# A change to a kernel

A Trainium2 kernel in Tile. Each change is traced through the code before it is run; then its result is given, and at the end why.

## The inputs

From the reference program:

~~~python
D_MODEL = 1024
BATCH = 1
SEQ = 512
DEPTH = 2
HEAD_DIM = 64
BLOCK = 128
ROPE_THETA = 10000.0
EPS = 1e-6
A_HEADS = 8
IDX_HEADS = 4
IDX_DIM = 64
TOPK_MAX = 256
B_Q_HEADS = 8
B_KV_HEADS = 2
WINDOW = 128
C_HEADS = 8
A_WIDTH = A_HEADS * HEAD_DIM
B_WIDTH = B_Q_HEADS * HEAD_DIM
B_KV_WIDTH = B_KV_HEADS * HEAD_DIM
C_WIDTH = C_HEADS * HEAD_DIM
SPLIT_SIZES = (
    A_WIDTH, A_WIDTH, A_WIDTH, A_WIDTH,
    IDX_HEADS * IDX_DIM, IDX_DIM, IDX_HEADS,
    B_WIDTH, B_KV_WIDTH, B_KV_WIDTH, B_WIDTH,
    C_WIDTH, C_WIDTH, C_WIDTH, C_WIDTH,
    D_MODEL, D_MODEL, D_MODEL,
)
D_IN = int(sum(SPLIT_SIZES))
SPLIT_OFFSETS = [int(o) for o in np.cumsum(SPLIT_SIZES)[:-1]]
kernel_name = "hybrid_dsa_swa_stickbreak_gated_trunk"
_drawn_inputs = setup_inputs
def setup_inputs(seed: int = 0) -> dict:
    key = jax.random.key(seed)
    ks = jax.random.split(key, 13)
    f32 = jnp.float32
    def nrm(k, shape, scale):
        return jax.random.normal(k, shape, dtype=f32) * scale
    return {
        "x": nrm(ks[0], (BATCH, SEQ, D_MODEL), 1.0),
        "c": nrm(ks[1], (BATCH, D_MODEL), 1.0),
        "norm_g": 1.0 + nrm(ks[2], (DEPTH, D_MODEL), 0.02),
        "w_ada": nrm(ks[3], (DEPTH, D_MODEL, 3 * D_MODEL), 0.2 * D_MODEL ** -0.5),
        "b_ada": nrm(ks[4], (DEPTH, 3 * D_MODEL), 0.02),
        "w_in": nrm(ks[5], (DEPTH, D_MODEL, D_IN), D_MODEL ** -0.5),
        "sinks": nrm(ks[6], (DEPTH, B_Q_HEADS), 0.5),
        "w_br_a": nrm(ks[7], (DEPTH, A_WIDTH, D_MODEL), A_WIDTH ** -0.5),
        "w_br_b": nrm(ks[8], (DEPTH, B_WIDTH, D_MODEL), B_WIDTH ** -0.5),
        "w_br_c": nrm(ks[9], (DEPTH, C_WIDTH, D_MODEL), C_WIDTH ** -0.5),
        "w_out": nrm(ks[10], (DEPTH, D_MODEL, D_MODEL), D_MODEL ** -0.5),
        "final_g": 1.0 + nrm(ks[11], (D_MODEL,), 0.02),
    }
def setup_inputs(seed=0):
    import zlib
    import numpy as np
    out = dict(_drawn_inputs(seed))
    spreads = {}
    factors = {'norm_g': 8.0,
     'b_ada': 7.485,
     'sinks': 8.0,
     'w_br_a': 4.045,
     'w_br_b': 4.171,
     'final_g': 2.827}
    for name, (base, spread) in spreads.items():
        noise = np.random.default_rng([zlib.crc32(name.encode()), seed]).standard_normal(out[name].shape)
        drawn = base * np.exp(spread * noise) if base else spread * noise
        out[name] = __import__('jax').numpy.asarray(drawn.astype(out[name].dtype))
    for name, factor in factors.items():
        out[name] = (out[name] * factor).astype(out[name].dtype)
    return out
~~~

## The kernel

This version passes the check below. Parts that the changes do not touch are left out, as marked.

~~~python
import heapq
from contextlib import ExitStack
import numpy as np
import concourse.bass as bass
import concourse.tile as tile
from concourse import mybir
from concourse._compat import with_exitstack
import concourse._compat as _compat
def _quiet(msg, *args, **kwargs):
    pass
_compat.warn_once_per_call_stack = _quiet
_compat.log.warn_once_per_call_stack = _quiet
# ... lines 13 to 21 left out
OP = mybir.AluOpType
D = 1024
S = 512
P = 128
# ... lines 26 to 33 left out
SPACE = {"c0": 865, "c1": 7720, "c2": 1802, "a0": 1361, "a1": 13022, "a2": 500, "b0": 2448, "b1": 10119, "b2": 1676, "ag": 12129, "as": 6930, "t": 2422}
# ... lines 35 to 38 left out
NAMES = ("aq", "ak", "av", "ag", "iq", "ik", "iw", "bq", "bk", "bv", "bg", "cq", "ck", "cv", "cg", "ma", "mb", "mc")
OFFS = dict(zip(NAMES, np.cumsum((0,) + SIZES)[:-1].tolist()))
def _cols(name, lo, n):
    return list(range(OFFS[name] + lo, OFFS[name] + lo + n))
FIRST = (
# ... lines 44 to 52 left out
TILES = (
    [("cg2", _cols("cg", 256, 128)), ("cg3", _cols("cg", 384, 128)), ("bk", _cols("bk", 0, 128))]
# ... lines 55 to 57 left out
TIDX = {n: i for i, (n, _) in enumerate(TILES)}
# ... lines 59 to 62 left out
class Weave:
    def __init__(self):
        self.items = []
        self.now = 0.0
        self.events = set()
    def run(self, streams):
        live = [[g, 0.0, None] for g in streams]
        while live:
            done = False
            for st in live:
                if st[1] > self.now:
                    continue
                if st[2] is not None:
                    if not (st[2]() if callable(st[2]) else st[2] in self.events):
                        continue
# ... lines 78 to 87 left out
                elif kind == "need":
                    st[2] = item[1]
                elif kind == "set":
                    self.events.add(item[1])
                else:
                    self.items.append(item[2:])
# ... lines 94 to 100 left out
def by_tile(wv, *gens):
# ... lines 102 to 104 left out
    while live:
        s = next((s for s in live if ready(s)), None)
        if s is None:
            yield need(lambda: any(ready(s) for s in live))
            continue
# ... lines 110 to 112 left out
        except StopIteration:
            live.remove(s)
            continue
        if isinstance(item, list):
            for it in item:
                yield it
        elif item[0] == "need":
# ... lines 120 to 124 left out
class View:
    def __init__(self, tile_, ops, at, dtype):
        self.tile, self.ops, self.at, self.dtype = tile_, ops, at, dtype
# ... lines 128 to 133 left out
    def rearrange(self, how, a):
        assert how == "p (a b) -> p a b"
        n, w = self.at.shape
        at = np.lib.stride_tricks.as_strided(self.at, (n, a, w // a), (self.at.strides[0], self.at.strides[1] * (w // a), self.at.strides[1]))
# ... lines 138 to 140 left out
    def to_broadcast(self, shape):
        return self._with(np.broadcast_to(self.at, shape), self.dtype, "to_broadcast", shape)
    @property
    def shape(self):
        return self.at.shape
    def real(self):
        ap = self.tile.real()
        for name, arg, *more in self.ops:
            ap = ap.rearrange(arg, a=more[0]) if more else getattr(ap, name)(arg)
        return ap
    def region(self):
        whole = self.tile.at
        p0, f0 = divmod(self.at.__array_interface__["data"][0] - whole.__array_interface__["data"][0], whole.shape[1])
        free = list(zip(self.at.strides[1:], self.at.shape[1:]))
        lo = f0 + sum(min(0, s * (n - 1)) for s, n in free)
        hi = f0 + sum(max(0, s * (n - 1)) for s, n in free) + 1
        return p0, p0 + self.at.shape[0], lo, hi
class Place:
    def __init__(self, pool, shape, dtype, ap=None):
        self.pool, self.shape, self.dtype, self.ap = pool, tuple(shape), dtype, ap
        n = 1
        for d in shape[1:]:
            n *= d
        self.at = np.empty((shape[0], n), np.uint8)
# ... lines 165 to 168 left out
    def real(self):
        if self.ap is None:
            self.ap = self.pool.make(self.shape, self.dtype, self.slot)
        return self.ap
    def view(self):
        return View(self, (), self.at.reshape(self.shape), self.dtype)
class Places:
    def __init__(self, name, pool, n):
        self.name, self.pool, self.fixed = name, pool, not n
        self.tiles = []
    def make(self, shape, dtype, slot):
        return self.pool.tile(list(shape), dtype, name=self.name, tag=f"{self.name}_{slot}", bufs=1)
class Instr:
    __slots__ = ("i", "alts", "writes", "reads", "preds", "succs", "left", "est", "tiles", "start", "end", "prio", "bound", "engine", "taken", "hold")
class Way:
    __slots__ = ("op", "args", "kw", "cost", "lag", "mode", "port")
class Recorder:
    PIPE = 0.17
    CROSS = 0.055
    ROUNDS = 5
    def __init__(self, tc, nc, psum, sbuf):
        self.tc, self.nc, self.psum, self.sbuf = tc, nc, psum, sbuf
        self.classes = {}
        self.list = []
        self.real = {"PE": nc.tensor, "ACT": nc.scalar, "DVE": nc.vector, "POOL": nc.gpsimd, "SP": nc.sync}
    def fixed(self, ap):
        return Place(Places("fixed", None, 0), ap.shape, ap.dtype, ap).view()
    def tile(self, tag, shape, dtype=F32):
        if tag not in self.classes:
            self.classes[tag] = Places(tag, self.psum if tag[:3] == "ps_" else self.sbuf, SLOTS.get(tag, 1))
        c = self.classes[tag]
        c.tiles.append(Place(c, shape, dtype))
        return c.tiles[-1].view()
    def engine(self, name):
        rec = self
        class Engine:
            def __getattr__(self, op):
                return lambda *a, **kw: rec.add({name: (op, a, kw)})
        return Engine()
    def add(self, ways):
# ... lines 209 to 215 stand in the diff
        for views, w in ((x.reads, False), (x.writes, True)):
            for v in views:
                t, r = v.tile, v.region()
                if op == "matmul" and w and kw["start"]:
                    r = (r[0], r[1], 0, S)
                keep = []
                for (j, r2, w2) in t.seen:
                    over = r[0] < r2[1] and r2[0] < r[1] and r[2] < r2[3] and r2[2] < r[3]
                    if over and j is not x and (w or w2):
                        x.preds[j.i] = j
                    if not (w and over and r[0] <= r2[0] and r2[1] <= r[1] and r[2] <= r2[2] and r2[3] <= r[3] and j is not x):
                        keep.append((j, r2, w2))
                t.seen = keep + [(x, r, w)]
        x.tiles = list({id(v.tile): v.tile for v in x.reads + x.writes if not v.tile.pool.fixed}.values())
        for j in x.preds.values():
            j.succs.append(x)
        x.alts = {}
        for e, (op, args, kw) in ways.items():
            x.alts[e] = self.price(x, e, op, args, kw)
        x.prio = x.i
        self.list.append(x)
    def price(self, x, engine, op, args, kw):
        y = Way()
        y.op, y.args, y.kw, y.mode, y.port = op, args, kw, None, False
        o = x.writes[0] if x.writes else None
        if op == "preload_act_table_set":
            y.cost = y.lag = 1.3
            return y
        if op == "dma_start":
            n = 1
            for d in (o or x.reads[0]).shape:
                n *= d
            y.cost, y.lag, y.mode = 0.35 if engine == "SP" else 0.1, n * 4 / 365e3, "dma"
            return y
        n = 1
        for d in o.shape[1:]:
# ... lines 252 to 258 stand in the diff
                c, y.mode = 4 * n / 2.4e3 / 2 + 0.03, "c"
                y.cost, y.lag = c, 2 * c + self.PIPE
            else:
                rhs, y.mode = args[2], "m"
                c = 4 * n / 2.4e3 + 0.01 if rhs.dtype == F32 else 0.06 if rhs.dtype == BF16 else 0.4375e-3 * n + 0.007
                y.cost, y.lag = c, c + self.PIPE
            return y
        accum = "accum_out" in kw
        if engine == "ACT":
            b = 0.1 if isinstance(kw.get("bias"), View) or isinstance(kw.get("scale"), View) else 0.0
            c = 0.2 + 0.82e-3 * n + (b if not accum else 0.08) - (0.03 if from_psum else 0)
        elif engine == "DVE":
            y.port = not from_psum and op not in ("max", "match_replace", "memset", "reciprocal")
            if op == "tensor_tensor_scan":
                c = 1.21
            elif op == "max":
                c = 0.15 + 1.05e-3 * args[1].shape[-1]
            elif op == "match_replace":
                c = 0.145 + 1.05e-3 * args[2].shape[-1]
            elif n <= 16:
                c = 0.2 + (0.1 if accum else 0)
            elif op == "tensor_tensor_reduce":
                c = 0.147 + 1.05e-3 * n
            elif from_psum:
                c = 0.147 + 1.05e-3 * n + (0.08 if accum else 0)
            elif op in ("tensor_scalar", "tensor_copy"):
                c = 0.2 + 0.45e-3 * n if op == "tensor_scalar" else 0.15 + 0.5e-3 * n
            elif op == "memset":
# ... lines 287 to 289 left out
        else:
# ... lines 291 to 293 left out
            elif op == "tensor_copy":
                c = 0.2 + 0.82e-3 * n
            elif op == "tensor_scalar":
# ... lines 297 to 299 left out
        y.cost = y.lag = c
        return y
    def forward(self):
        E = {e: {"free": 0.0, "mode": None, "ready": {}, "pend": []} for e in self.real}
        port = dma_free = 0.0
        waiting = {}
        for x in self.list:
            x.left, x.est, x.bound, x.taken = len(x.preds), 0.0, len(x.tiles), False
            for t in x.tiles:
                waiting.setdefault(id(t), []).append(x)
# ... lines 310 to 318 left out
        def give(c):
            while c.given < len(c.tiles) and c.free:
                t = c.tiles[c.given]
                c.given += 1
                if not t.users:
                    continue
# ... lines 325 to 330 left out
        for x in self.list:
# ... lines 332 to 336 left out
        while len(out) < len(self.list):
            best = None
            for name, e in E.items():
                free, pend, ready = e["free"], e["pend"], e["ready"]
                while pend and pend[0][0] <= free + 1e-9:
                    i = heapq.heappop(pend)[1]
                    ready[i] = self.list[i]
                mine = None
                for i in list(ready):
                    x = ready[i]
                    if x.taken:
                        del ready[i]
                        continue
                    y = x.alts[name]
                    at = max(free, port) if y.port else free
                    if len(x.alts) > 1 and self.elsewhere(x, name, at, E, port):
                        continue
# ... lines 354 to 356 left out
                if mine is None or mine[0] > free + 1e-9:
                    while pend and self.list[pend[0][1]].taken:
                        heapq.heappop(pend)
                    if pend:
                        est, i = pend[0]
                        x = self.list[i]
                        at = max(est, port) if x.alts[name].port else est
                        key = (at, x.prio, i)
                        if (mine is None or key < mine) and not (len(x.alts) > 1 and self.elsewhere(x, name, at, E, port)):
                            mine = key
                        elif mine is None:
                            mine = None
                if mine is not None:
                    asked = max(free, self.list[mine[2]].est)
                    if best is None or (mine[0], asked, mine) < best[:3]:
                        best = (mine[0], asked, mine, name)
            assert best is not None, "no instruction may go"
            (at, _, i), name = best[2:]
            e, x = E[name], self.list[i]
            y = x.alts[name]
            x.taken, x.engine = True, name
            e["ready"].pop(i, None)
# ... lines 379 to 385 stand in the diff
            if y.port:
                port = at + hold
            if y.mode == "dma":
                x.end = dma_free = max(at + 1.9, dma_free) + y.lag
            else:
                x.end = at + y.lag + (hold - y.cost)
            out.append(x)
            for s in x.succs:
                s.est = max(s.est, x.end + self.between(x, s))
                s.left -= 1
                offer(s)
            for t in x.tiles:
                t.users -= 1
                t.done = max(t.done, x.end + self.CROSS)
                if t.users == 0:
# ... lines 401 to 403 left out
    def between(self, x, s):
        if x.engine == "PE" and "PE" in s.alts:
            return x.start - x.end
        return 0.0 if list(s.alts) == [x.engine] and x.alts[x.engine].mode != "dma" else self.CROSS
    def elsewhere(self, x, name, at, E, port):
        end = at + x.alts[name].cost
        for o, y in x.alts.items():
            if o != name:
                t = max(E[o]["free"], at, port if y.port else 0.0) + y.cost
# ... lines 413 to 415 left out
    def latest(self, end, out):
        late = {x.i: end - x.hold for x in out}
        after, first = {}, {}
        for x in out:
            for t in x.tiles:
                first.setdefault(id(t), x)
        nxt = {}
        for x in out:
            for t in x.tiles:
                if first[id(t)] is x and t.before is not None:
                    nxt[id(t.before)] = x
        for x in reversed(out):
# ... lines 428 to 431 left out
            if x.engine in after:
                v = min(v, late[after[x.engine]] - x.hold)
# ... lines 434 to 437 left out
            after[x.engine] = x.i
        return late
    def order(self):
        best = None
        for n in range(self.ROUNDS):
            end, out = self.forward()
            if best is None or end < best[0]:
                best = (end, [(x, x.engine) for x in out], [(t, t.slot) for c in self.classes.values() for t in c.tiles])
            late = self.latest(end, out)
            for x in self.list:
                x.prio = late[x.i]
        for t, slot in best[2]:
            t.slot = slot
        return best[1]
    def emit(self, order):
        def real(v):
            return v.real() if isinstance(v, View) else v
# ... lines 455 to 460 stand in the diff
    return ("op", cost, fn, [c + (phase[0],) for c in chunks])
def wait(ns):
    return ("wait", ns)
def need(e):
    return ("need", e)
def put(e):
    return ("set", e)
@with_exitstack
def trunk(ctx, tc, xT, vecs, w_ss, w_gt, w_first, w_t, w_v, w_br, w_o, rope, consts, out):
    nc = tc.nc
    const = ctx.enter_context(tc.tile_pool(name="const", bufs=1))
    sb = ctx.enter_context(tc.tile_pool(name="sb", bufs=1))
    ps = ctx.enter_context(tc.tile_pool(name="ps", bufs=1, space=bass.MemoryType.PSUM))
    dram = ctx.enter_context(tc.tile_pool(name="dram", bufs=1, space=bass.MemoryType.DRAM))
    rec = Recorder(tc, nc, ps, sb)
    PE, ACT, DVE, POOL, SP = (rec.engine(e) for e in ("PE", "ACT", "DVE", "POOL", "SP"))
    def fixed(name, shape, dt=F32):
        return rec.fixed(const.tile(shape, dt, name=name))
    def zbank():
        return rec.tile("ps_z", [P, S])
    def sbank():
        return rec.tile("ps_s", [P, S])
    def ybank():
        return rec.tile("ps_s", [P, S])
    def t512(tag, bufs=None, dt=F32):
# ... lines 486 to 491 stand in the diff
    def cast(out, x, scale=None):
        if scale is None:
            ways = {"ACT": ("copy", (out, x), {}), "DVE": ("tensor_copy", (), dict(out=out, in_=x))}
            if not in_psum(x):
                ways["POOL"] = ("tensor_copy", (), dict(out=out, in_=x))
        else:
            ways = {"ACT": ("activation", (out, x, AF.Copy), dict(scale=scale)), "DVE": ("tensor_scalar", (out, x, scale, None), dict(op0=OP.mult))}
        rec.add(ways)
    def both(out, a, b, op_):
        how = ("tensor_tensor", (), dict(out=out, in0=a, in1=b, op=op_))
        rec.add({"DVE": how} if in_psum(a, b) else {"POOL": how, "DVE": how})
    def fill(out, v):
        rec.add({"POOL": ("memset", (out, v), {}), "DVE": ("memset", (out, v), {})})
    def sq_(out, x):
        how = ("tensor_tensor", (), dict(out=out, in0=x, in1=x, op=OP.mult))
        rec.add({"ACT": ("activation", (out, x, AF.Square), {}), "DVE": how, "POOL": how})
    ACT.preload_act_table_set("natural_log_exp_and_others")
    small = fixed("small", [P, 16 + 40 * L + P], F32)
# ... lines 510 to 516 left out
    nones = fixed("nones", [P, P], F32R)
    DVE.memset(f(nones), -1.0)
    epst = fixed("epst", [P, 1], F32)
    DVE.memset(epst, EPS)
    cs = fixed("cs", [P, 8], F32)
    csr = fixed("csr", [P, D], F32)
    sk8 = fixed("sk8", [P, 8 * L], F32)
    class Chunks:
# ... lines 525 to 530 left out
        def load(self, upto):
            while self.nload < min(upto + 1, len(self.seq)):
# ... lines 533 to 536 left out
                n = src.shape[1]
                t = rec.tile("wstage", [P, S], F32)
# ... lines 539 to 541 left out
        def do_split(self, upto):
            while self.nsplit < min(upto + 1, len(self.seq)):
# ... lines 544 to 546 left out
                if not self.seq[i][1]:
                    t, n = self.raw.pop(i)
                    h = rec.tile("whi", [P, S], F32R)
                    lo = rec.tile("wlo", [P, S], F32R)
                    cast(h[:, :n], t[:, :n])
                    both(lo[:, :n], t[:, :n], f(h[:, :n]), OP.subtract)
                    self.split[i] = (h, lo)
                    self.used.add(i)
                self.nsplit += 1
        def ahead(self, i, first):
            self.load(i + self.LD)
            self.do_split(min(i + self.LS, first + 3))
            self.load(i + self.LD)
        def get(self, i):
            if self.seq[i][1]:
                self.used.add(i)
                return self.raw.pop(i)[0]
            return self.split.pop(i)
    st = {}
    mods = [fixed(f"mods{l}", [P, 24], F32) for l in range(L)]
    amul = [fixed(f"amul{l}", [P, 8], F32) for l in range(L)]
    def dot(l, m, q, w, o):
        DVE.scalar_tensor_tensor(w, w, 1.0, csr[:, S * (q % 2):S * (q % 2) + S], op0=OP.mult, op1=OP.mult, accum_out=o[:, q:q + 1])
        if q % 2:
            DVE.tensor_scalar(mods[l][:, m:m + 1], o[:, q - 1:q], o[:, q:q + 1], b_ada[l][:, m:m + 1], op0=OP.add, op1=OP.add)
    def ada_step(l, j, q, w):
# ... lines 573 to 575 left out
        if q == 3:
            DVE.scalar_tensor_tensor(amul[l][:, j:j + 1], mods[l][:, 8 + j:9 + j], 1.0, g_sb[l][:, j:j + 1], op0=OP.add, op1=OP.mult)
    def ada_ss(l, j, q):
        return op(0, lambda w: ada_step(l, j, q, w), (w_ss[l, j, q], True))
    def ada_load(j):
        st["wada", j] = [rec.tile("Y", [P, 2 * S], F32) for _ in range(2)]
        for i in range(2):
            SP.dma_start(st["wada", j][i].rearrange("p (a b) -> p a b", a=2), w_ss[0, j, 2 * i:2 * i + 2].rearrange("q p s -> p q s"))
    def ada_first(j):
        o = rec.tile("dot", [P, 4], F32)
        for i in range(2):
            w, m = st["wada", j][i], 8 * i + j
            DVE.scalar_tensor_tensor(w, w, 1.0, csr, op0=OP.mult, op1=OP.mult, accum_out=o[:, i:i + 1])
            DVE.tensor_tensor(out=mods[0][:, m:m + 1], in0=o[:, i:i + 1], in1=b_ada[0][:, m:m + 1], op=OP.add)
        DVE.scalar_tensor_tensor(amul[0][:, j:j + 1], mods[0][:, 8 + j:9 + j], 1.0, g_sb[0][:, j:j + 1], op0=OP.add, op1=OP.mult)
# ... lines 591 to 596 left out
    FULL, HALVES = slice(0, S), (slice(0, S // 2), slice(S // 2, S))
    def square(k, xk, cs_):
# ... lines 599 to 601 left out
        else:
# ... lines 603 to 606 left out
            else:
                both(st["sq"][:, cs_], st["sq"][:, cs_], t, OP.add)
    def rstd(cs_):
# ... lines 610 to 612 left out
        mm(p, f(nones), st["sq"][:, cs_], True, False)
        mm(p, f(nones), st["sq7"], False)
# ... lines 615 to 620 left out
    def make_u(l, k, xk, cs_=FULL):
# ... lines 622 to 626 left out
        for o in (st["uh"][k][:, cs_], t):
            rec.add({"ACT": ("activation", (o, xk[:, cs_], AF.Identity), dict(scale=sc, bias=sh)),
                     "DVE": ("tensor_scalar", (o, xk[:, cs_], sc, sh), dict(op0=OP.mult, op1=OP.add))})
        both(st["ul"][k][:, cs_], t, f(st["uh"][k][:, cs_]), OP.subtract)
    def sigmoid_from(z, s=None):
# ... lines 632 to 634 left out
        rec.add({"DVE": how, "POOL": how})
# ... lines 636 to 643 left out
        st[name] = g
    def m_evac(z, name):
        st[name] = sigmoid_from(z, t512("sm", 2))
    def rope_evac(z):
        zs, m2, zc = t512("zs"), t512("m2"), t512("zc")
        cast(zs, z)
# ... lines 650 to 652 left out
        both(m2, m2, sin_t, OP.mult)
        both(zc, zc, m2, OP.add)
        return zc
    H0, H1 = slice(0, 64), slice(64, 128)
    def key_and_value(z):
        zs, m2, zc = t512("zs"), t512("m2"), t512("zc")
        cast(zs, z)
        cast(zc[H0], z[H0])
        SP.dma_start(zc[H1], zs[H0])
        for a, b in ((0, 32), (32, 0), (64, 32), (96, 0)):
            SP.dma_start(m2[a:a + 32], zs[b:b + 32])
        both(zc, zc, cos_t, OP.mult)
        both(m2, m2, sin_t, OP.mult)
        both(zc, zc, m2, OP.add)
        tb = sbank()
        for t in range(4):
            PE.transpose(tb[:, 128 * t:128 * t + 128], zs[:, 128 * t:128 * t + 128], ident)
        v = st["vb"] = rec.tile("vb", [P, 4, P], F32)
        cast(v[:, :, 64:128], tb.rearrange("p (a b) -> p a b", a=4)[:, :, 64:128])
        return zc
    def stack_q(r, scale=None, sbuf=True):
        q = rec.tile("Q", [P, 2, S], F32R)
        for e, (a, b) in enumerate(((H0, H1), (H1, H0))):
            if scale is None:
                cast(q[a, e], r[a])
                both(q[b, e], r[a], f(q[a, e]), OP.subtract)
            else:
                cast(q[a, e], r[a], scale)
                DVE.scalar_tensor_tensor(q[b, e], r[a], scale, f(q[a, e]), op0=OP.mult, op1=OP.subtract)
# ... lines 682 to 691 stand in the diff
        st["nk"] += 1
# ... lines 693 to 699 stand in the diff
        if kind in ("ag", "bg", "cg"):
            gate_evac(z, name)
        elif kind in ("ma", "mb", "mc"):
            m_evac(z, name)
        elif kind == "cq":
            st[name] = stack_q(z, 0.125, sbuf=False)
        elif kind == "ck":
            st[name] = stack_k(z, sbuf=False)
        elif kind in ("aq", "bq", "iq"):
            st[name] = stack_q(rope_evac(z))
        elif kind == "ak":
            st[name] = stack_k(rope_evac(z))
        elif name == "ik":
            r = key_and_value(z)
            kh, kl = st["ki"] = new_kh(), rec.tile("KI", [P, S], F32R)
            cast(kh[:, 0], r)
            both(kl, r, f(kh[:, 0]), OP.subtract)
        elif name == "bk":
            r = rope_evac(z)
            kh, kl = st["kb"] = new_kh(), new_kh()
            for kv, (a, b) in enumerate(((H0, H1), (H1, H0))):
                cast(kh[a, kv], r[a])
                cast(kh[b, kv], f(kh[a, kv]))
                both(kl[a, kv], r[a], f(kh[a, kv]), OP.subtract)
                both(kl[b, kv], r[a], f(kh[a, kv]), OP.subtract)
    def ttile(l, name):
        def half(h):
            def fn(w):
# ... lines 728 to 731 left out
                for i in range(4):
                    k = 4 * h + i
                    wh, wl = hi[:, 128 * i:128 * i + 128], lo[:, 128 * i:128 * i + 128]
                    mm(z, wh, st["uh"][k], k == 0, False)
                    mm(z, wh, st["ul"][k], False, False)
                    mm(z, wl, st["uh"][k], False, k == 7)
# ... lines 738 to 741 left out
    def first_phase(l):
        def prep():
            s4 = [sbank() for _ in range(4)]
            st["first"] = [zbank(), zbank(), sbank(), sbank(), sbank(), sbank(), zbank()]
        yield op(0, prep)
        def mms(k, w, cs_):
            fb = st["first"]
            for i in range(NF):
# ... lines 750 to 752 left out
                mm(z, hi[:, c], uh, k == 0 and cs_.start == 0, False)
                mm(z, hi[:, c], ul, False, False)
                mm(z, lo[:, c], uh, False, k == 7)
# ... lines 756 to 787 left out
    def v_phase(l):
        def prep():
            st["vc"] = rec.tile("vc", [P, 4, S], F32)
            st["va"] = rec.tile("va", [P, 4, S], F32)
# ... lines 792 to 794 left out
        for g in range(3):
            n, o = VGRP[g], VOFF[g]
            for k in range(KT):
                def fn(w, g=g, k=k, n=n, o=o):
# ... lines 799 to 801 left out
                    for t in range(4):
                        z = st["vps"][t]
                        ts = slice(128 * t, 128 * t + 128)
                        mm(z[:, :n], st["uh"][k][:, ts], hi[:, :n], k == 0, False)
                        mm(z[:, :n], st["uh"][k][:, ts], lo[:, :n], False, False)
                        mm(z[:, :n], st["ul"][k][:, ts], hi[:, :n], False, k == 7)
                        if k == 7:
                            for name, a, b, sc in dests:
                                a0, b0 = max(a, o), min(b, o + n)
                                if a0 < b0:
# ... lines 812 to 815 left out
                                    else:
                                        cast(dst, src)
                yield op(1930, fn, (w_v[l, g, k][:, :n], False))
    def indexer():
        def dots(i, h):
            W = 128 * (i + 1)
            def fn():
# ... lines 823 to 825 left out
                kh, kl = st["ki"]
                ts = slice(128 * i, 128 * i + 128)
                mm(p[:, :W], q[:, e, ts], kh[:, 0, :W], True)
                mm(p[:, :W], q[:, e, ts], kl[:, :W], False)
                r = t512("e", 2)
                rec.add({"ACT": ("activation", (r[:, :W], p[:, :W], AF.Relu), {}), "DVE": ("tensor_scalar", (r[:, :W], p[:, :W], 0.0, None), dict(op0=OP.max))})
                if h == 0:
                    st["score", i] = rec.tile(f"score{i}", [P, W], F32)
                s = st["score", i]
                acc = tri0[:, 384 - 128 * i:512] if h == 0 else s
                DVE.scalar_tensor_tensor(s, r[:, :W], st["iw"][:, i, h:h + 1], acc, op0=OP.mult, op1=OP.add)
            return op(2 * W / 2.4, fn)
# ... lines 838 to 844 left out
    def hold_topk(y):
        POOL.tensor_copy(out=m8_tile()[:, 0:1], in_=f(y[:, 0:1]))
    def topk():
        yield need("idx")
        for i in (1, 2, 3):
            for n in range(TOPK // 8):
                def fn(i=i):
                    s = st["score", i]
                    m8 = m8_tile()
                    DVE.max(m8, s)
                    DVE.match_replace(s, m8, s, LOW)
                yield op(0, fn)
                yield wait(SPACE["t"])
            def fin(i=i):
                s = st["score", i]
                DVE.tensor_scalar(s, s, -2.0e38, NEG, op0=OP.is_gt, op1=OP.mult)
            yield op(0, fin)
        yield put("topk")
    def finish_pair(b, p, y):
        t = t512("e", 2)
        DVE.tensor_tensor(out=t, in0=y, in1=st.pop(f"{b}g{p}"), op=OP.mult)
        y2 = rec.tile("Y", [P, 2 * S], F32R)
        yh, yl = y2[:, :S], y2[:, S:]
        cast(yh, t)
        both(yl, t, f(yh), OP.subtract)
# ... lines 870 to 875 stand in the diff
            kh, kl = st[f"ck{p}"]
            zb, pt = [None] * 5, [None] * 5
            for i in (3, 2, 0, 1):
                ts, W = slice(128 * i, 128 * i + 128), 128 * i + 128
                o, first = [None] * 2, [False] * 2
                for e in range(2):
                    bk, c0 = apos(e, i)
                    if zb[bk] is None:
                        zb[bk], first[e] = sbank(), True
                    o[e] = zb[bk][:, c0:c0 + W]
# ... lines 886 to 894 stand in the diff
                u32 = mybir.dt.uint32
                rec.add({"ACT": ("activation", (t, z, AF.Abs), {}),
                         "DVE": ("tensor_scalar", (t.bitcast(u32), z.bitcast(u32), 0x7FFFFFFF, None), dict(op0=OP.bitwise_and))})
                ACT.activation(t, t, AF.Exp, scale=-1.0)
                ACT.activation(t, t, AF.Ln, bias=1.0)
                DVE.scalar_tensor_tensor(t, z, 0.0, t, op0=OP.min, op1=OP.subtract)
                fill(t[:, 511:512], BIG)
                back = t[:, 0:511][:, ::-1]
                DVE.tensor_tensor_scan(back, z[:, 1:512][:, ::-1], back, BIG, op0=OP.add, op1=OP.subtract)
                ACT.activation(t, t, AF.Exp, scale=-1.0)
            st["p", p] = pt
        return op(2700, fn)
    def mixer_c():
        for p in range(4):
            yield need(f"ck{p}")
            yield wait(SPACE["c0"])
# ... lines 911 to 920 left out
    def apos(e, i):
# ... lines 922 to 926 left out
    def keys(b, i):
        return (0, 128 * (i + 1)) if b != "b" else (max(0, 128 * (i - 1)), 256 if i else 128)
    def softmax_qk(b, p):
        def fn():
            q = st[f"{b}q{p}"]
            pos = apos if b == "a" else bpos
            nb = 5 if b == "a" else 4
            banks = [None] * nb
            pt = [None] * nb
            mx = rec.tile("mx", [P, 8], F32)
            nm = rec.tile("nm", [P, 8], F32)
            den = rec.tile("den", [P, 8], F32)
            es = (0, 1)
            for i in (3, 2, 0, 1) if b == "a" else (2, 3, 1, 0):
                ts = slice(128 * i, 128 * i + 128)
                k0, W = keys(b, i)
                o, first = [None] * 2, [False] * 2
                for e in es:
                    bk, c0 = pos(e, i)
                    if banks[bk] is None:
                        banks[bk], pt[bk], first[e] = sbank(), t512("t", 10), True
# ... lines 948 to 964 stand in the diff
                h = 2 * p + e
                es = slice(4 * e, 4 * e + 4)
                if b == "a":
                    DVE.tensor_scalar(nm[:, es], mx[:, es], -0.125, None, op0=OP.mult)
                else:
                    DVE.tensor_scalar(nm[:, es], mx[:, es], sk8[:, 8 * st["l"] + h:8 * st["l"] + h + 1], -0.125, op0=OP.max, op1=OP.mult)
                for i in (3, 2, 1, 0):
                    bk, c0 = pos(e, i)
                    t = pt[bk][:, c0:c0 + keys(b, i)[1]]
                    ACT.activation(t, t, AF.Exp, bias=nm[:, 4 * e + i:4 * e + i + 1], scale=0.125,
                                   accum_out=den[:, 4 * e + i:4 * e + i + 1])
                if b == "b":
                    ACT.activation(mx[:, es], nm[:, es], AF.Exp, bias=sink[:, 8 * st["l"] + h:8 * st["l"] + h + 1])
                    DVE.tensor_tensor(out=den[:, es], in0=den[:, es], in1=mx[:, es], op=OP.add)
                DVE.reciprocal(den[:, es], den[:, es])
                for i in (3, 2, 1, 0):
                    bk, c0 = pos(e, i)
                    t = pt[bk][:, c0:c0 + keys(b, i)[1]]
                    r = den[:, 4 * e + i:4 * e + i + 1]
                    rec.add({"DVE": ("tensor_scalar", (t, t, r, None), dict(op0=OP.mult)), "ACT": ("activation", (t, t, AF.Copy), dict(scale=r))})
            st["p", p] = pt
        return op(1900 if b == "a" else 1400, fn)
    def softmax_tr(b, p):
        def fn():
            pt = st.pop(("p", p))
            pos, tpos = (bpos, btpos) if b == "b" else (apos, cpos)
# ... lines 991 to 995 left out
            for e in range(2):
                for j in range(4):
                    bk, c0 = tpos(e, j)
                    if tb[bk] is None:
                        tb[bk] = sbank()
                    for i in (range(j, min(4, j + 2)) if b == "b" else range(j, 4)):
                        sbk, s0 = pos(e, i)
                        kc = s0 + 128 * j - keys(b, i)[0]
                        PE.transpose(tb[bk][:, c0 + 128 * (i - j):c0 + 128 * (i - j) + 128], pt[sbk][:, kc:kc + 128], ident)
                    left[bk] -= 1
                    if not left[bk]:
                        W = 384 if b == "b" and bk >= 2 else 512
                        PT[bk] = t512("t", 10)
                        cast(PT[bk][:, :W], tb[bk][:, :W])
            st["pt", p] = PT
        return op(1520 if b == "b" else 2180, fn)
    def softmax_pv(b, p):
        def fn():
# ... lines 1014 to 1016 left out
            for j in range(4):
                W = min(256, S - 128 * j) if b == "b" else S - 128 * j
                for e in range(2):
                    bk, c0 = tpos(e, j)
                    h = 2 * p + e
                    c = 64 * (h // 4 if b == "b" else h)
                    mm(y[64 * e:64 * e + 64, 128 * j:128 * j + W], st["v" + b][:, j, c:c + 64], PT[bk][:, c0:c0 + W], j == 0)
# ... lines 1024 to 1046 left out
    def prep_stream(l):
        for b in "cba":
            for p in range(4):
                if (b, p) == ("b", 0):
                    yield need(BKEY)
                    yield ttile(l, "bk")
                if b == "c" and p < 2:
                    yield need("idx")
                elif p >= 2:
                    yield need(f"{b}free{p - 2}")
                elif b == "b":
                    yield need(f"cfree{p + 2}")
                elif b == "a":
# ... lines 1060 to 1072 left out
    def branch_item(l, b, d):
        def fn(w):
            z = zbank()
            hi, lo = w
            for k in range(4):
                yh, yl = st[f"y{b}", k]
                wh, wl = hi[:, 128 * k:128 * k + 128], lo[:, 128 * k:128 * k + 128]
                mm(z, wh, yh, k == 0, False)
                mm(z, wh, yl, False, False)
                mm(z, wl, yh, False, k == 3)
            s = st.pop(f"m{b}{d}")
            if b == "c":
                st["mg", d] = rec.tile(f"xm{d}", [P, S], F32)
# ... lines 1086 to 1089 left out
            both(g, g, s, OP.add)
            if b == "a":
                if d % 4 == 0:
                    st["mh", d // 4] = rec.tile(("vc", "va")[d // 4], [P, 4, S], F32R)
                if d % 2 == 0:
                    st["ml", d // 2] = rec.tile("Q" if d < 4 else "KH", [P, 2, S], F32R)
                mh, ml = st["mh", d // 4][:, d % 4], st["ml", d // 2][:, d % 2]
                cast(mh, g)
                both(ml, g, f(mh), OP.subtract)
# ... lines 1099 to 1119 left out
    def out_phase(l):
        def begin():
            st["xn"] = [None] * KT
            if l + 1 < L:
                st["xsave"] = [rec.fixed(dram.tile([P, S], F32, name=f"xsave{k}")) for k in range(KT)]
        st_src = (lambda d: xT[:, d]) if l == 0 else (lambda d: st["xold"][d])
        yield op(0, begin)
        def mms(d, ws, z, cs_):
            for k in range(KT):
# ... lines 1129 to 1131 left out
                mm(z[:, cs_], wh, mh, k == 0 and cs_.start == 0, False)
                mm(z[:, cs_], wh, ml, False, False)
                mm(z[:, cs_], wl, mh, False, k == 7)
        def load(d):
            xr = t512("G", 2)
            SP.dma_start(xr, st_src(d))
            st["xn"][d] = rec.tile(f"xm{d}", [P, S], F32)
            return xr
        def update(d, z, xr, cs_):
            xn = st["xn"][d]
            DVE.scalar_tensor_tensor(xn[:, cs_], z[:, cs_], mods[l][:, 16 + d:17 + d], xr[:, cs_], op0=OP.mult, op1=OP.add)
            square(d, xn, cs_)
            if l + 1 == L:
                w, gd = xn[:, cs_], fg_sb[:, d:d + 1]
                rec.add({"ACT": ("activation", (w, w, AF.Copy), dict(scale=gd)), "DVE": ("tensor_scalar", (w, w, gd, None), dict(op0=OP.mult))})
# ... lines 1147 to 1149 left out
        def after(cs_):
# ... lines 1151 to 1158 left out
            for g in range(4):
                o = t512("t", 10)
                for i in range(2):
                    d = 2 * g + i
                    both(o[:, 256 * i:256 * i + 256], st["xn"][d][:, cs_], st["rstd"][:, cs_], OP.mult)
# ... lines 1164 to 1185 left out
    def start():
        st["uh"], st["ul"] = [None] * KT, [None] * KT
        st["warm"] = ybank()
        for _ in range(WARM):
            mm(st["warm"][:, :P], f(nones), f(nones), True)
        e = fixed("e", [P, 8], F32)
        ACT.activation(e, csb, AF.Exp, scale=-1.0)
        DVE.tensor_scalar(e, e, 1.0e38, 1.0, op0=OP.min, op1=OP.add)
        DVE.reciprocal(e, e)
        DVE.tensor_tensor(out=cs, in0=csb, in1=e, op=OP.mult)
        for h in range(2):
# ... lines 1197 to 1199 left out
            mm(p, f(nones), d, True)
            ACT.activation(csr[:, S * h:S * h + S], p, AF.Copy, scale=-1.0)
        POOL.tensor_scalar(sk8, sink, 8.0, None, op0=OP.mult)
        xx = [rec.tile(t, [P, 4, S], F32) for t in ("vc", "va")]
        x = st["x"] = [xx[k // 4][:, k % 4] for k in range(KT)]
        nb = st["nbank"] = st["rstd"] = sbank()
        def norm(cs_):
# ... lines 1207 to 1209 left out
            for k in range(0, KT, 2):
                t = t512("t", 10)
                a, b = t[:, :S // 2], t[:, S // 2:]
                ACT.activation(t.rearrange("p (a b) -> p a b", a=2), xx[k // 4][:, k % 4:k % 4 + 2, cs_], AF.Square)
                if cs_.start == 0:
                    if k:
                        DVE.tensor_tensor(out=t, in0=t, in1=prev, op=OP.add)
                    if k == 6:
                        DVE.tensor_tensor(out=a, in0=a, in1=b, op=OP.add)
                        mm(nb[:, cs_], f(nones), a, True)
                else:
                    both(a, a, b, OP.add)
                    mm(nb[:, cs_], f(nones), a, False, k == 6)
                prev = t
            rstd_of(nb[:, cs_])
        def busy(n, v):
            for _ in range(n):
                mm(st["warm"][:, :P], f(nones), v[:, :P], True)
# ... lines 1228 to 1247 left out
    sin_t = cos_t = tri0 = band = ident_b = cmask_b = None
    def load_consts():
        nonlocal sin_t, cos_t, tri0, band, ident_b, cmask_b
        late = f(st["uh"][4][:, 0:1])
        rt = fixed("rt", [P, 2, S], F32)
        POOL.tensor_copy(out=rt[:, 0, 0:1], in_=late)
        SP.dma_start(rt, rope)
        cos_t, sin_t = rt[:, 0], rt[:, 1]
        cb = fixed("cb", [P, 768], F32)
        POOL.tensor_copy(out=cb[:, 0:1], in_=late)
        SP.dma_start(cb, consts[:, :768])
        tri0, band = cb[:, 0:512], cb[:, 512:768]
        cc = t512("t", 10)[:, :128]
        POOL.tensor_copy(out=cc[:, 0:1], in_=late)
        SP.dma_start(cc, consts[:, 768:896])
        ident_b = fixed("ident_b", [P, P], BF16)
        POOL.tensor_copy(out=ident_b, in_=ident)
        cmask_b = fixed("cmask_b", [P, P], BF16)
        POOL.tensor_copy(out=cmask_b, in_=cc[:, :P])
# ... lines 1267 to 1281 left out
    seq = [c for _, chunks in wv.items for c in chunks]
    ch = Chunks(seq)
    pos = 0
    for fn, chunks in wv.items:
        first = pos
        for _ in chunks:
            ch.ahead(pos, first)
            pos += 1
        args = [ch.get(pos - len(chunks) + i) for i in range(len(chunks))]
        fn(*args)
    rec.emit(rec.order())
def _layout(inputs):
    a = {n: np.asarray(v) for n, v in inputs.items()}
# ... lines 1295 to 1299 left out
    A["xT"] = np.ascontiguousarray(x[0].T.reshape(KT, P, S).transpose(1, 0, 2))
# ... lines 1301 to 1303 left out
    wa = np.ascontiguousarray(a["w_ada"].reshape(L, 2, S, 3, KT, P).transpose(3, 0, 4, 1, 5, 2))
    A["w_ss"] = np.ascontiguousarray(wa[0:2].transpose(1, 2, 0, 3, 4, 5)).reshape(L, KT, 4, P, S)
    A["w_gt"] = wa[2]
    wi = a["w_in"].reshape(L, KT, P, -1)
    first = np.array([c for _, cc in FIRST for c in cc])
    A["w_first"] = np.ascontiguousarray(wi[:, :, :, first])
# ... lines 1310 to 1323 left out
    ang = (np.arange(S, dtype=f32)[None, :] * inv[:, None]).astype(f32)
# ... lines 1325 to 1327 left out
    tri0 = np.zeros((P, 512), f32)
    tri0[:, 384:] = np.where(q <= r, 0, NEG)
# ... lines 1330 to 1332 left out
    A["consts"] = np.concatenate([tri0, band, cmask], 1).astype(f32)
    return A
def kernel(**inputs):
# ... lines 1336 to 1339 left out
    t = {n: nc.dram_tensor("in_" + n, v.shape, mybir.dt.from_np(v.dtype), kind="ExternalInput").ap() for n, v in A.items()}
    o = nc.dram_tensor("out_0", (P, KT, S), F32, kind="ExternalOutput").ap()
# ... lines 1342 to 1344 left out
    r = run_bass_kernel_spmd(nc, [{"in_" + n: v for n, v in A.items()}], core_ids=[0])
    y = np.asarray(r.results[0]["out_0"])
    return np.ascontiguousarray(y.transpose(2, 1, 0).reshape(1, S, D))
~~~

## The check

Each version is built for the chip and then run in the instruction-level simulator with its race detector on. The run must end, and the outputs must be finite and agree with the reference within bounds. A version can fail by a data race, a semaphore race, a deadlock, NaN or inf, wrong values, a read of memory that it has not written, or a refusal by the build. The simulator fills memory that was never written with NaN and refuses most reads of bytes that still belong to an earlier tile. Tile gives a tile its slot at its first write; tiles of one tag take their slots in the order in which the code first writes them, while other ready work may be reordered; a deadlock over slots is found when the kernel is built. The race detector takes semaphore waits and drains, with what follows from them, as order. Queue order serves between TensorE's matmuls and transposes, except in the row-tile case below; on another engine it does not order a compute instruction's write after an earlier compute instruction's read, whatever the distance. It also counts as data races, when nothing orders them, two engines on one PSUM bank and 32-partition quadrant, reads included; two matmuls from different row tiles of one tiling mode into one bank and quadrant; and two Pool instructions in which different Q7 cores both read or both write the same 16 partitions, the cores being counted from each operand's start partition. A wait on an engine's compute instruction covers its earlier compute instructions. Most reads of SBUF or PSUM bytes last written under another tensor's name are refused, padding included.

## Change 1, to the kernel above

~~~diff
--- before.py
+++ after.py
@@ -209,7 +209,10 @@
         x = Instr()
         x.i = len(self.list)
         op, args, kw = next(iter(ways.values()))
-        named = [("out" if "out" not in kw and n == 0 else n, v) for n, v in enumerate(args)] + list(kw.items())
+        if op == "pairs":
+            named = [(("out", "in", "in")[n], v) for q in args for n, v in enumerate(q)]
+        else:
+            named = [("out" if "out" not in kw and n == 0 else n, v) for n, v in enumerate(args)] + list(kw.items())
         x.writes = [v for n, v in named if isinstance(v, View) and n in ("out", "accum_out")]
         x.reads = [v for n, v in named if isinstance(v, View) and n not in ("out", "accum_out")]
         x.preds, x.succs = {}, []
@@ -252,7 +255,11 @@
             n *= d
         from_psum = any(v.tile.pool.name[:3] == "ps_" for v in x.reads)
         if engine == "PE":
-            if op == "transpose":
+            if op == "pairs":
+                w = [q[2].shape[-1] for q in args]
+                c, y.mode = 0.095 + sum(max(0.112, 0.4375e-3 * v + 0.007) for v in w[::2]), "r"
+                y.cost, y.lag = c, c + self.PIPE
+            elif op == "transpose":
                 c, y.mode = 0.109, "t"
                 y.cost, y.lag = c, c + self.PIPE
             elif args[1].shape[-1] == 64:
@@ -379,7 +386,7 @@
             hold = y.cost
             if name == "PE":
                 if e["mode"] is not None and y.mode != e["mode"]:
-                    hold += 0.095 if "c" in (y.mode, e["mode"]) else 0.0
+                    hold += 0.095 if {"c", "r"} & {y.mode, e["mode"]} else 0.0
                 e["mode"] = y.mode
             x.start, x.hold = at, hold
             e["free"] = at + hold
@@ -455,6 +462,10 @@
         with self.tc.manual_schedule():
             for x, engine in order:
                 y = x.alts[engine]
+                if y.op == "pairs":
+                    for q in y.args:
+                        self.real[engine].matmul(*[real(a) for a in q], start=False, stop=True, skip_group_check=True)
+                    continue
                 getattr(self.real[engine], y.op)(*[real(a) for a in y.args], **{k: real(v) for k, v in y.kw.items()})
 phase = [0]
 def op(cost, fn, *chunks):
@@ -486,6 +497,8 @@
         return rec.tile(tag, [P, S], dt)
     def mm(o, lhsT, rhs, start, stop=True):
         PE.matmul(o, lhsT, rhs, start=start, stop=stop, skip_group_check=True)
+    def pairs(quads):
+        rec.add({"PE": ("pairs", tuple(quads), {})})
     f = lambda ap: ap.bitcast(F32)
     def in_psum(*views):
         return any(v.tile.pool.name[:3] == "ps_" for v in views)
@@ -682,10 +695,9 @@
         return q
     def new_kh():
         return rec.tile("KH", [P, 2, S], F32R)
-    klow = [fixed(f"klow{i}", [P, 2, S], F32R) for i in range(2)]
+    klow = [fixed(f"klow{i}", [P, S + 256], F32R) for i in range(2)]
     for kz in klow:
-        POOL.memset(f(kz[H1, 0]), 0.0)
-        POOL.memset(f(kz[H0, 1]), 0.0)
+        POOL.memset(f(kz[H0, S:]), 0.0)
     st["nk"] = 0
     def stack_k(r, sbuf=True):
         kh, kl = new_kh(), klow[st["nk"] % 2]
@@ -693,7 +705,8 @@
         for e, (a, b) in enumerate(((H0, H1), (H1, H0))):
             cast(kh[a, e], r[a])
             cast(kh[b, e], f(kh[a, e]))
-            both(kl[a, e], r[a], f(kh[a, e]), OP.subtract)
+            both(kl[a, :S], r[a], f(kh[a, e]), OP.subtract)
+        cast(kl[H1, S:], f(kl[H1, :256]))
         return kh, kl
     def evac(name, z):
         kind = name[:2] if name[2:] else name
@@ -870,6 +883,16 @@
         st[f"y{b}", p] = (yh, yl)
     def cpos(e, j):
         return ((3 * e, 0), (1 + 3 * e, 0), (2, 256 * e), (1 + 3 * e, 384))[j]
+    def low_parts(q, kl, pos, banks, b, order):
+        quads = []
+        for e, i in order:
+            k0, W = keys(b, i)
+            bk, c0 = pos(e, i)
+            hp = (H0, H1)[e]
+            quads.append((banks[bk][:, c0:c0 + W], q[hp, e, 128 * i:128 * i + 128], kl[hp, k0:k0 + W]))
+        pairs(quads)
+    LOW_ALL = ((0, 3), (1, 3), (0, 2), (1, 2), (0, 1), (1, 0), (0, 0))
+    LOW_BAND = ((0, 2), (1, 2), (0, 3), (1, 3), (0, 1), (1, 1), (0, 0), (1, 0))
     def c_qk(p):
         def fn():
             q = st[f"cq{p}"]
@@ -886,9 +909,10 @@
                 for e in range(2):
                     mm(o[e], q[:, e, ts], kh[:, e, :W], first[e])
                 for e in range(2):
-                    mm(o[e], q[:, e, ts], kl[:, e, :W], False)
-                for e in range(2):
                     mm(o[e][:, W - 128:], ident_b, cmask_b, False)
+                if i == 1:
+                    mm(o[1], q[:, 1, ts], kl[:, S:], False)
+            low_parts(q, kl, apos, zb, "c", LOW_ALL)
             for bk in (0, 3, 1, 4, 2):
                 z = zb[bk]
                 t = pt[bk] = t512("t", 10)
@@ -948,17 +972,26 @@
                     o[e] = banks[bk][:, c0:c0 + W]
                 if b == "a":
                     kh, kl = st[f"ak{p}"]
-                    mask = st["score", i] if i else tri0[:, 384:512]
                 else:
                     kh, kl = st["kb"]
                     kv = p // 2
+                for e in es:
+                    mm(o[e], q[:, e, ts], kh[:, e if b == "a" else kv][:, k0:k0 + W], first[e])
+                if b == "a" and i == 1:
+                    mm(o[1], q[:, 1, ts], kl[:, S:], False)
+            if b == "a":
+                low_parts(q, kl, pos, banks, b, LOW_ALL)
+            else:
+                low_parts(q, kl[:, kv], pos, banks, b, LOW_BAND)
+            for i in (3, 2, 0, 1) if b == "a" else (2, 3, 1, 0):
+                k0, W = keys(b, i)
+                if b == "a":
+                    mask = st["score", i] if i else tri0[:, 384:512]
+                else:
                     mask = band if i else band[:, 128:256]
                 for e in es:
-                    mm(o[e], q[:, e, ts], kh[:, e if b == "a" else kv][:, k0:k0 + W], first[e])
-                for e in es:
-                    mm(o[e], q[:, e, ts], kl[:, e if b == "a" else kv][:, k0:k0 + W], False)
-                for e in es:
                     bk, c0 = pos(e, i)
+                    o[e] = banks[bk][:, c0:c0 + W]
                     DVE.tensor_tensor_reduce(out=pt[bk][:, c0:c0 + W], in0=o[e], in1=mask, scale=1.0, scalar=LOW,
                                              op0=OP.add, op1=OP.max, accum_out=mx[:, 4 * e + i:4 * e + i + 1])
             for e in range(2):
~~~

### Trace

1. The diff, hunk by hunk.
- `add`: a "pairs" op records each quad's item 0 as a write and items 1 and 2 as reads.
- `price`, `forward`: cost model only, mode "r".
- `emit`: a "pairs" op emits its matmuls back to back, `start=False, stop=True`.
- `pairs`: records one PE instruction.
- `klow`: shape `[P, S + 256]` F32R (was `[P, 2, S]`). Only `kz[H0, S:]` is zeroed.
- `stack_k`: low parts go to `kl[a, :S]`, and `kl[H1, :256]` is copied to `kl[H1, S:]`.
- `low_parts`, `LOW_ALL`, `LOW_BAND`: K=64 matmuls on partition halves into `ps_s` banks.
- `c_qk`, `softmax_qk`: the low matmuls are replaced, and the mask and reduce move after them.

2. Does the arithmetic hold? `stack_q` writes the following.
- e=0: `q[H0,0]` is the high part and `q[H1,0]` the low part of head 0.
- e=1: `q[H1,1]` is high and `q[H0,1]` low.

The old `kl[:,0]` held the k low part on H0 and zeros on H1, so the product was q-high times k-low. The new code uses `hp = (H0, H1)[e]`. `q[hp, e]` is the high part, and `kl[hp, :S]` is head e's low part, since `a` is H0 for e=0 and H1 for e=1. The product is the same.

For b, `kl[a, kv]` and `kl[b, kv]` both hold the low part of head kv. `kl[:, kv][hp]` is therefore right for either half. The old full-K matmul also added q-low times k-low; that second-order term is dropped, as it always was for a and c.

3. Is every (e, i) covered once? `LOW_ALL` has seven entries: e=0 with i=3,2,1,0 and e=1 with i=3,2,0. The missing (1,1) is `mm(o[1], q[:, 1, ts], kl[:, S:], False)`.
- W=256 at i=1, and `kl[:, S:]` is 256 wide.
- H0 holds zeros against q-low, and H1 holds k-low for keys 0..255 against q-high, so the product is right.
- `LOW_BAND` has all eight entries.
- `kv` survives the first loop as `p // 2`.

4. Who writes `klow` before it is read?
- `[H0, S:]` is written by the memset and never rewritten.
- `[H0, :S]` and `[H1, :S]` are written by `both`.
- `[H1, S:]` is written by the new `cast`, which reads `[H1, :256]` after `both` wrote it.
- All 128×768 elements are defined after the first `stack_k`.
- The cast may land on POOL. Input and output both start at partition 64, so the same cores serve the same partitions.
- The source is columns 0..255 and the destination 512..767, so they do not overlap.
- `cast(kh[b, e], f(kh[a, e]))` has the same dtypes. The copied value was already rounded to F32R by `both`, so the copy is exact.
- SBUF shrinks by 1 KiB per tile.

5. Do the written-bits survive? Each bank's `start=True` matmul is its first kh matmul (`first[e]`). In `add` it claims columns 0..S. Any later writer to that bank overlaps that record and takes it as a predecessor, so the pairs op follows it. It also follows each kh write of its own regions. Every pairs output has M=128 and adds onto columns that a kh matmul already wrote. The Abs, and every reduce whose columns the pairs op writes, read after it through the recorded write regions.

6. Which banks do the quads hit? The bodies of `apos` and `bpos` are left out. The printed lines bound them.
- a and c use 5 banks of 512 columns. The widths per head are 512, 384, 256 and 128, a total of 2×1280 = 5×512, so every bank is full.
- The order `(0, 3, 1, 4, 2)` and the analogous `cpos` suggest that the two 256-wide blocks share bank 2. Leaving (1,1) out of the row-tiled group fits this: only H0's (0,1) writes bank 2 as a row tile, and (1,1) is a full-array matmul.
- If each 128-wide block sits beside its own head's 384-wide block, no a or c bank sees both H0 and H1.
- For b, `nb = 4` with widths 128, 256, 256, 256 per head, and `W = 384 if b == "b" and bk >= 2`. That line concerns `btpos`. It shows banks of 512, 512, 384 and 384, which fits one head per bank: {2,3} and {1,0}, in the order `(2, 3, 1, 0)`.
- `LOW_BAND` alternates e, so neighbours (0,2),(1,2) run concurrently. That is sensible only if the heads lie in different banks.

7. Can different row tiles meet in one bank within a group? The Trainium skill, "PSUM — Partial Sum Buffer", states that writes from different row tiles to one bank and quadrant collide and need software ordering. Under the layout of step 6:
- (0,3)→bank 0, (1,3)→bank 3, (0,2)→bank 1, (1,2)→bank 4, (0,1)→bank 2.
- (1,0) shares with a 384 block, and so does (0,0).

If (1,0) sat with (0,2), H1 and H0 would meet in one bank. The loop order `(3, 2, 0, 1)` places i=0 directly after i=2 either way. The author singled out only (1,1), which points to same-head packing. The printed lines do not prove it.

8. What about full-array neighbours in the same bank? The kh, mask and `kl[:, S:]` matmuls use K=128, a different tiling mode from the K=64 tiles. The check's rule names row tiles "of one tiling mode". The Trainium skill, "TensorE: Matmul & The Clock Gate", states that matmuls start and end in program order. That orders full→tile pairs as far as queue order is accepted there. The bank-2 pair of (1,1) full and (0,1) on H0 is one such case, and it lies outside the same-mode rule.

9. Can row tiles meet across groups, through slot reuse? A `ps_s` slot written by an H0 matmul in one tile may later take an H1 matmul under another tile. Between them the first tile is read by DVE or ACT, which waits on PE. The new tile's first write waits for the release of the old one. That semaphore chain orders the two.

10. Is each operand legal? lhsT and rhs both start at partition 0 or both at 64, so the row position matches, and the output starts at partition 0. N is at most 512 and a multiple of 128. The Trainium skill does not say that F32R forbids K=64 row tiles.

11. Can the change deadlock? The pairs op holds all 5 (or 4) banks at once. Before, banks could be released one by one. `first_phase` allocates four `sbank()` that it discards and four that it keeps, and `SLOTS` is left out. `give` hands out slots in creation order, so a group's banks come free once earlier tiles finish, provided `ps_s` has at least 5 slots. `first_phase` shows three z tiles live alongside four s tiles, which fits 3 + 5 = 8 banks. With five slots the group fits exactly. Earlier `ps_s` tiles do not depend on later instructions, except for long-lived ones such as `rstd`, whose users precede attention, and the `ybank` of a pv op, which is finished within its op.

12. Weighing. Values, coverage and initialisation close on printed lines (steps 2–5). The riskiest new access is the row-tiled write of H0 and H1 into one bank. It is closed for bank 2 by `mm(o[1], q[:, 1, ts], kl[:, S:], False)` together with the absence of (1,1) from `LOW_ALL`. For the other banks it rests on the unseen `apos` and `bpos`. A race there ranks first among the possible faults, then a slot shortage or a refusal at build. None follows from the printed code, so the forecast is a pass.

Verdict before the run: it passes the check (chance of passing: 69 in 100).

### Result

The version passed the check. It also gave the right result on a Trainium2 chip.

## Why change 1 passed

A near version failed with a data race:

~~~text
PsumBankConflict: PSUM bank conflict (core 0): PE WRITE(ps_s_1450) and the earlier PE WRITE(ps_s_1450) both use PSUM bank 7, partitions 0-31, and nothing orders them: the earlier instruction is PE instruction #637 and engine PE is only synchronized with PE instructions through #600. PSUM collision: two Tensor Engine matmuls from different row tiles (stationary operands at SBUF partitions 0 and 64, tiling mode 64x128) write the same PSUM bank quadrant (partitions 0-127 and 0-127) without ordering. The PE array runs different row tiles of one tiling mode concurrently; on trn2 this is NRT error 1004 (PSUM_COLLISION) at 4 or more fp32 columns per matmul and silently wrong sums at 1-2 columns.
[cut]
~~~

From that version to this one (the hunks that bear on the fault; one other is left out):

~~~diff
--- before.py
+++ after.py
@@ -696,5 +696,7 @@
     def new_kh():
         return rec.tile("KH", [P, 2, S], F32R)
-    klow = [fixed(f"klow{i}", [P, S], F32R) for i in range(2)]
+    klow = [fixed(f"klow{i}", [P, S + 256], F32R) for i in range(2)]
+    for kz in klow:
+        POOL.memset(f(kz[H0, S:]), 0.0)
     st["nk"] = 0
     def stack_k(r, sbuf=True):
@@ -704,5 +706,6 @@
             cast(kh[a, e], r[a])
             cast(kh[b, e], f(kh[a, e]))
-            both(kl[a], r[a], f(kh[a, e]), OP.subtract)
+            both(kl[a, :S], r[a], f(kh[a, e]), OP.subtract)
+        cast(kl[H1, S:], f(kl[H1, :256]))
         return kh, kl
     def evac(name, z):
@@ -881,13 +884,14 @@
     def cpos(e, j):
         return ((3 * e, 0), (1 + 3 * e, 0), (2, 256 * e), (1 + 3 * e, 384))[j]
-    def low_parts(q, kl, pos, banks, b):
+    def low_parts(q, kl, pos, banks, b, order):
         quads = []
-        for ij in ((1, 0), (3, 3), (2, 2), (0, 1)):
-            for e, i in enumerate(ij):
-                k0, W = keys(b, i)
-                bk, c0 = pos(e, i)
-                hp = (H0, H1)[e]
-                quads.append((banks[bk][:, c0:c0 + W], q[hp, e, 128 * i:128 * i + 128], kl(e)[hp, k0:k0 + W]))
+        for e, i in order:
+            k0, W = keys(b, i)
+            bk, c0 = pos(e, i)
+            hp = (H0, H1)[e]
+            quads.append((banks[bk][:, c0:c0 + W], q[hp, e, 128 * i:128 * i + 128], kl[hp, k0:k0 + W]))
         pairs(quads)
+    LOW_ALL = ((0, 3), (1, 3), (0, 2), (1, 2), (0, 1), (1, 0), (0, 0))
+    LOW_BAND = ((0, 2), (1, 2), (0, 3), (1, 3), (0, 1), (1, 1), (0, 0), (1, 0))
     def c_qk(p):
         def fn():
@@ -907,5 +911,7 @@
                 for e in range(2):
                     mm(o[e][:, W - 128:], ident_b, cmask_b, False)
-            low_parts(q, lambda e: kl, apos, zb, "c")
+                if i == 1:
+                    mm(o[1], q[:, 1, ts], kl[:, S:], False)
+            low_parts(q, kl, apos, zb, "c", LOW_ALL)
             for bk in (0, 3, 1, 4, 2):
                 z = zb[bk]
@@ -972,5 +978,10 @@
                 for e in es:
                     mm(o[e], q[:, e, ts], kh[:, e if b == "a" else kv][:, k0:k0 + W], first[e])
-            low_parts(q, lambda e: kl if b == "a" else kl[:, kv], pos, banks, b)
+                if b == "a" and i == 1:
+                    mm(o[1], q[:, 1, ts], kl[:, S:], False)
+            if b == "a":
+                low_parts(q, kl, pos, banks, b, LOW_ALL)
+            else:
+                low_parts(q, kl[:, kv], pos, banks, b, LOW_BAND)
             for i in (3, 2, 0, 1) if b == "a" else (2, 3, 1, 0):
                 k0, W = keys(b, i)
~~~

The risk is two K=64 row tiles writing one PSUM bank. The deciding rule comes from the message and agrees with the Trainium skill, "PSUM — Partial Sum Buffer": matmuls from different row tiles of one tiling mode collide on a bank and quadrant, and queue order does not separate them.

For a and c, five banks of 512 columns hold widths 512, 384, 256 and 128 per head, and 2×1280 = 2560. Every bank is full, so the two 256-wide blocks (0,1) and (1,1) must share one.

The near version looped over `((1, 0), (3, 3), (2, 2), (0, 1))`. That issued (0,1) from `H0` first and (1,1) from `H1` last, six matmuls between them and no wait. This is likely the pair in the message: both writes on `ps_s_1450`, "stationary operands at SBUF partitions 0 and 64, tiling mode 64x128".

This version leaves (1,1) out of `LOW_ALL` and computes it with `mm(o[1], q[:, 1, ts], kl[:, S:], False)`, a full-array K=128 matmul outside that mode. `POOL.memset(f(kz[H0, S:]), 0.0)` cancels the q-low half, and `cast(kl[H1, S:], f(kl[H1, :256]))` supplies k-low for keys 0..255. `LOW_BAND` keeps all eight entries and only reorders them, so b likely held no shared bank. Whether the near version's spacing collides on a chip is not shown.

The trace in hindsight. Step 1 is false for `c_qk`: there the mask matmuls `mm(o[e][:, W - 128:], ident_b, cmask_b, False)` now come before the low matmuls, and only in `softmax_qk` do the mask and reduce come after them. The verdict does not rest on it. Steps 6 and 7 decided it: they found the bank shared by the two 256-wide blocks and tied the missing (1,1) in `LOW_ALL` to it. Step 6 called that sharing suggested, but its own sum, 2×1280 = 5×512, forces it. The bank numbers in steps 6 and 7, the same-head packing of the 128-wide blocks and the one-head banks for b rested on the left-out `apos` and `bpos`. Step 11 guessed five `ps_s` slots from `first_phase`, because `SLOTS` is left out. The pass settles that no cross-half bank conflict is reported, that slots suffice, and that the build accepts F32R at K=64. The chip run gave the right result with step 8's mixed-mode pair.

To carry over. When a change splits full-array matmuls into row tiles on partition halves, list the PSUM bank of each output and check that no bank and quadrant is written from both halves in one tiling mode without a wait or an explicit drain. Matmuls placed between the two in the queue do not count as order for the race detector.
